# First-head opening: moving the parameter-row copies on the scalar engine to a later trip, with a matching wait added on the tensor engine

A Trainium2 kernel in raw Bass, reviewed for correctness before it was run.

## The reference

~~~python
import math
import jax, jax.numpy as jnp
from jax import lax
import numpy as np
D_MODEL = 2048
BATCH = 1
SEQ = 256
DEPTH = 2
DEC_BATCH = 8
DEC_SEQ = 8
PAST_LEN = 2048
PAGE_SIZE = 128
N_META = 16
N_EVEN = (DEPTH + 1) // 2
N_ODD = DEPTH // 2
D_A = D_MODEL // 2
H_A = 8
BS_A = D_A // H_A
CONV_A = 4
C_RG = 8.0
D_B = D_MODEL // 2
H_B = 8
DK_B = D_B // H_B
DV_B = D_B // H_B
CHUNK_B = 64
LB_FLOOR = 1e-30
D_C = D_MODEL // 2
GROUP_C = 16
G_C = D_C // GROUP_C
P_C = 64
D_FF = ((8 * D_MODEL // 3 + 127) // 128) * 128
CONV_F = 3
EPS = 1e-6
EVEN_SPLITS = (D_A, D_A, D_B, D_B, D_B, D_B)
EVEN_SPLIT_IDX = tuple(int(v) for v in np.cumsum(EVEN_SPLITS)[:-1])
kernel_name = "hybrid_rglru_hgrn2_s5_convffn_step"
F32 = jnp.float32
def rmsnorm(x, g):
    xf = x.astype(F32)
    y = xf * lax.rsqrt(jnp.mean(xf * xf, axis=-1, keepdims=True) + EPS)
    return (y * g.astype(F32)).astype(x.dtype)
def causal_dwconv(x, buf, w, b):
    width = w.shape[0]
    T = x.shape[1]
    xp = jnp.concatenate([buf.astype(x.dtype), x], axis=1)
    y = jnp.zeros_like(x) + b.astype(x.dtype)
    for k in range(width):
        y = y + w[k].astype(x.dtype) * xp[:, k:k + T]
    return y, xp[:, T:]
def linear_scan(a, b):
    def comb(l, r):
        al, bl = l
        ar, br = r
        return al * ar, ar * bl + br
    _, h = lax.associative_scan(comb, (a, b), axis=1)
    return h
def complex_scan(ar, ai, br, bi):
    def comb(l, r):
        a1r, a1i, b1r, b1i = l
        a2r, a2i, b2r, b2i = r
        return (a2r * a1r - a2i * a1i, a2r * a1i + a2i * a1r,
                a2r * b1r - a2i * b1i + b2r, a2r * b1i + a2i * b1r + b2i)
    _, _, sr, si = lax.associative_scan(comb, (ar, ai, br, bi), axis=1)
    return sr, si
def rg_lru(xc, h0, w_r, b_r, w_i, b_i, lam, reset_first):
    B_, T, _ = xc.shape
    xf = xc.astype(F32)
    xh = xf.reshape(B_, T, H_A, BS_A)
    r = jax.nn.sigmoid(jnp.einsum('bthi,hij->bthj', xh, w_r.astype(F32)) + b_r.astype(F32)).reshape(B_, T, D_A)
    ig = jax.nn.sigmoid(jnp.einsum('bthi,hij->bthj', xh, w_i.astype(F32)) + b_i.astype(F32)).reshape(B_, T, D_A)
    log_a = -C_RG * r * jax.nn.softplus(-lam.astype(F32))
    a = jnp.exp(log_a)
    mult = jnp.sqrt(-jnp.expm1(2.0 * log_a))
    if reset_first:
        mult = mult.at[:, 0].set(1.0)
    b = mult * ig * xf
    b = b.at[:, 0].add(a[:, 0] * h0.astype(F32))
    h = linear_scan(a, b)
    return h, h[:, -1]
def gla_chunk(S0, q, logf, k, v):
    C = q.shape[1]
    bcum = jnp.cumsum(logf, axis=1)
    causal = jnp.tril(jnp.ones((C, C), dtype=bool))[None, :, :, None, None]
    diff = bcum[:, :, None] - bcum[:, None, :]
    decay = jnp.where(causal, jnp.exp(jnp.where(causal, diff, 0.0)), 0.0)
    attn = jnp.einsum('bthk,btshk,bshk->bhts', q, decay, k)
    o = jnp.einsum('bhts,bshv->bthv', attn, v) + jnp.einsum('bthk,bhkv->bthv', q * jnp.exp(bcum), S0)
    b_end = bcum[:, -1]
    kd = k * jnp.exp(b_end[:, None] - bcum)
    S = jnp.exp(b_end)[..., None] * S0 + jnp.einsum('bshk,bshv->bhkv', kd, v)
    return S, o
def hgrn2(q, fz, v, g, S0, lb, gn, is_prompt):
    B_, T, _ = q.shape
    qf = q.astype(F32).reshape(B_, T, H_B, DK_B)
    fzf = fz.astype(F32).reshape(B_, T, H_B, DK_B)
    vf = v.astype(F32).reshape(B_, T, H_B, DV_B)
    lbh = jnp.clip(lb.astype(F32), 0.0, 1.0).reshape(H_B, DK_B)
    logf = jnp.logaddexp(jnp.log(jnp.maximum(lbh, LB_FLOOR)), jnp.log1p(-lbh) + jax.nn.log_sigmoid(fzf))
    k = (1.0 - lbh) * jax.nn.sigmoid(-fzf)
    if is_prompt:
        S, o_meta = gla_chunk(S0, qf[:, :N_META], logf[:, :N_META], k[:, :N_META], vf[:, :N_META])
        n = (T - N_META) // CHUNK_B
        def to_chunks(t):
            return t[:, N_META:].reshape(B_, n, CHUNK_B, H_B, t.shape[-1]).swapaxes(0, 1)
        def step(S_c, inp):
            return gla_chunk(S_c, *inp)
        S, o_c = lax.scan(step, S, (to_chunks(qf), to_chunks(logf), to_chunks(k), to_chunks(vf)))
        o_real = o_c.swapaxes(0, 1).reshape(B_, T - N_META, H_B, DV_B)
        o = jnp.concatenate([o_meta, o_real], axis=1)
    else:
        S, o = gla_chunk(S0, qf, logf, k, vf)
    o = o * lax.rsqrt(jnp.mean(o * o, axis=-1, keepdims=True) + EPS)
    o = o.reshape(B_, T, D_B) * gn.astype(F32) * jax.nn.silu(g.astype(F32))
    return o, S
def s5(u, s0_re, s0_im, lam_re, lam_im, log_dt, bmat_re, bmat_im, cmat_re, cmat_im, d_skip):
    B_, T, _ = u.shape
    uf = u.astype(F32).reshape(B_, T, G_C, GROUP_C)
    lr = lam_re.astype(F32)
    li = lam_im.astype(F32)
    dt = jnp.exp(log_dt.astype(F32))[:, None]
    mag = jnp.exp(lr * dt)
    ar = mag * jnp.cos(li * dt)
    ai = mag * jnp.sin(li * dt)
    den = lr * lr + li * li
    zr = ((ar - 1.0) * lr + ai * li) / den
    zi = (ai * lr - (ar - 1.0) * li) / den
    br_ = bmat_re.astype(F32)
    bi_ = bmat_im.astype(F32)
    bb_re = zr[..., None] * br_ - zi[..., None] * bi_
    bb_im = zr[..., None] * bi_ + zi[..., None] * br_
    xr = jnp.einsum('btgc,gpc->btgp', uf, bb_re)
    xi = jnp.einsum('btgc,gpc->btgp', uf, bb_im)
    s0r = s0_re.astype(F32)
    s0i = s0_im.astype(F32)
    xr = xr.at[:, 0].add(ar * s0r - ai * s0i)
    xi = xi.at[:, 0].add(ar * s0i + ai * s0r)
    sr, si = complex_scan(jnp.broadcast_to(ar, xr.shape), jnp.broadcast_to(ai, xr.shape), xr, xi)
    y = (jnp.einsum('btgp,gcp->btgc', sr, cmat_re.astype(F32))
         - jnp.einsum('btgp,gcp->btgc', si, cmat_im.astype(F32))
         + d_skip.astype(F32).reshape(G_C, GROUP_C) * uf)
    return y.reshape(B_, T, D_C), sr[:, -1], si[:, -1]
def conv_ffn(x, buf, g, w_up, w_gate, cw, cb, w_down):
    h = rmsnorm(x, g)
    up = h @ w_up.astype(x.dtype)
    upc, new_buf = causal_dwconv(up, buf, cw, cb)
    act = jax.nn.gelu(upc) * (h @ w_gate.astype(x.dtype))
    return x + act @ w_down.astype(x.dtype), new_buf
def trunk(x, a_conv, a_h, b_S, c_re, c_im, f_conv, is_prompt,
          g_mix, w_in_e, conv_a_w, conv_a_b, w_ra, b_ra, w_ia, b_ia, lam_a, lb_all, gn_b, w_out_e,
          w_in_c, lam_re, lam_im, log_dt, bmat_re, bmat_im, cmat_re, cmat_im, d_skip, w_glu_v, w_glu_g,
          g_ffn, w_up, w_gate, conv_f_w, conv_f_b, w_down, g_final):
    n_a_conv, n_a_h, n_b_S, n_c_re, n_c_im, n_f = [], [], [], [], [], []
    dt_ = x.dtype
    for l in range(DEPTH):
        h = rmsnorm(x, g_mix[l])
        if l % 2 == 0:
            i = l // 2
            z = h @ w_in_e[i].astype(dt_)
            xa, ga, q, fz, v, gb = jnp.split(z, EVEN_SPLIT_IDX, axis=-1)
            xc, nb = causal_dwconv(xa, a_conv[i], conv_a_w[i], conv_a_b[i])
            ha, hl = rg_lru(xc, a_h[i], w_ra[i], b_ra[i], w_ia[i], b_ia[i], lam_a[i], is_prompt)
            out_a = ha * jax.nn.gelu(ga.astype(F32))
            out_b, S = hgrn2(q, fz, v, gb, b_S[i].astype(F32), lb_all[i], gn_b[i], is_prompt)
            mix = jnp.concatenate([out_a, out_b], axis=-1).astype(dt_) @ w_out_e[i].astype(dt_)
            n_a_conv.append(nb)
            n_a_h.append(hl)
            n_b_S.append(S)
        else:
            j = l // 2
            u = h @ w_in_c[j].astype(dt_)
            y, sr, si = s5(u, c_re[j], c_im[j], lam_re[j], lam_im[j], log_dt[j],
                           bmat_re[j], bmat_im[j], cmat_re[j], cmat_im[j], d_skip[j])
            y = jax.nn.gelu(y).astype(dt_)
            mix = (y @ w_glu_v[j].astype(dt_)) * jax.nn.sigmoid(y @ w_glu_g[j].astype(dt_))
            n_c_re.append(sr)
            n_c_im.append(si)
        x = x + mix
        x, fb = conv_ffn(x, f_conv[l], g_ffn[l], w_up[l], w_gate[l], conv_f_w[l], conv_f_b[l], w_down[l])
        n_f.append(fb)
    y = rmsnorm(x, g_final)
    return (y, jnp.stack(n_a_conv), jnp.stack(n_a_h), jnp.stack(n_b_S),
            jnp.stack(n_c_re), jnp.stack(n_c_im), jnp.stack(n_f))
def setup_inputs(seed: int = 0) -> dict:
    key = jax.random.key(seed)
    ks = iter(jax.random.split(key, 64))
    def nrm(shape, scale):
        return scale * jax.random.normal(next(ks), shape, F32)
    u_a = jax.random.uniform(next(ks), (N_EVEN, D_A), F32, 0.9, 0.999)
    a_base = u_a ** (1.0 / C_RG)
    lam_a = jnp.log(a_base) - jnp.log1p(-a_base)
    lam_im = math.pi * jnp.arange(P_C, dtype=F32)[None, None, :] + nrm((N_ODD, G_C, P_C), 0.01)
    log_dt = jax.random.uniform(next(ks), (N_ODD, G_C), F32, math.log(0.001), math.log(0.1))
    return {
        "x_prompt": nrm((BATCH, SEQ, D_MODEL), 1.0),
        "x_sample": nrm((DEC_BATCH, DEC_SEQ, D_MODEL), 1.0),
        "state_a_conv": nrm((N_EVEN, DEC_BATCH, CONV_A - 1, D_A), 1.0),
        "state_a_h": nrm((N_EVEN, DEC_BATCH, D_A), 0.5),
        "state_b_S": nrm((N_EVEN, DEC_BATCH, H_B, DK_B, DV_B), 0.5),
        "state_c_re": nrm((N_ODD, DEC_BATCH, G_C, P_C), 0.3),
        "state_c_im": nrm((N_ODD, DEC_BATCH, G_C, P_C), 0.3),
        "state_ffn_conv": nrm((DEPTH, DEC_BATCH, CONV_F - 1, D_FF), 1.0),
        "meta_tokens": nrm((N_META, D_MODEL), 1.0),
        "g_mix": 1.0 + nrm((DEPTH, D_MODEL), 0.05),
        "w_in_e": nrm((N_EVEN, D_MODEL, sum(EVEN_SPLITS)), D_MODEL ** -0.5),
        "conv_a_w": nrm((N_EVEN, CONV_A, D_A), CONV_A ** -0.5),
        "conv_a_b": nrm((N_EVEN, D_A), 0.01),
        "w_ra": nrm((N_EVEN, H_A, BS_A, BS_A), BS_A ** -0.5),
        "b_ra": nrm((N_EVEN, H_A, BS_A), 0.01),
        "w_ia": nrm((N_EVEN, H_A, BS_A, BS_A), BS_A ** -0.5),
        "b_ia": nrm((N_EVEN, H_A, BS_A), 0.01),
        "lam_a": lam_a,
        "lb_logits": nrm((N_EVEN, D_B), 1.0),
        "gn_b": 1.0 + nrm((N_EVEN, D_B), 0.05),
        "w_out_e": nrm((N_EVEN, D_A + D_B, D_MODEL), (D_A + D_B) ** -0.5),
        "w_in_c": nrm((N_ODD, D_MODEL, D_C), D_MODEL ** -0.5),
        "lam_re": -0.5 + nrm((N_ODD, G_C, P_C), 0.01),
        "lam_im": lam_im,
        "log_dt": log_dt,
        "bmat_re": nrm((N_ODD, G_C, P_C, GROUP_C), (2 * GROUP_C) ** -0.5),
        "bmat_im": nrm((N_ODD, G_C, P_C, GROUP_C), (2 * GROUP_C) ** -0.5),
        "cmat_re": nrm((N_ODD, G_C, GROUP_C, P_C), P_C ** -0.5),
        "cmat_im": nrm((N_ODD, G_C, GROUP_C, P_C), P_C ** -0.5),
        "d_skip": nrm((N_ODD, D_C), 0.5),
        "w_glu_v": nrm((N_ODD, D_C, D_MODEL), D_C ** -0.5),
        "w_glu_g": nrm((N_ODD, D_C, D_MODEL), D_C ** -0.5),
        "g_ffn": 1.0 + nrm((DEPTH, D_MODEL), 0.05),
        "w_up": nrm((DEPTH, D_MODEL, D_FF), D_MODEL ** -0.5),
        "w_gate": nrm((DEPTH, D_MODEL, D_FF), D_MODEL ** -0.5),
        "conv_f_w": nrm((DEPTH, CONV_F, D_FF), CONV_F ** -0.5),
        "conv_f_b": nrm((DEPTH, D_FF), 0.01),
        "w_down": nrm((DEPTH, D_FF, D_MODEL), D_FF ** -0.5),
        "g_final": 1.0 + nrm((D_MODEL,), 0.05),
    }
def reference(x_prompt, x_sample, state_a_conv, state_a_h, state_b_S, state_c_re, state_c_im, state_ffn_conv,
              meta_tokens, g_mix, w_in_e, conv_a_w, conv_a_b, w_ra, b_ra, w_ia, b_ia, lam_a, lb_logits, gn_b,
              w_out_e, w_in_c, lam_re, lam_im, log_dt, bmat_re, bmat_im, cmat_re, cmat_im, d_skip,
              w_glu_v, w_glu_g, g_ffn, w_up, w_gate, conv_f_w, conv_f_b, w_down, g_final):
    sm = jax.nn.softmax(lb_logits.astype(F32), axis=0)
    lb_all = jnp.clip(jnp.cumsum(sm, axis=0) - sm[0:1], 0.0, 1.0)
    B_ = x_prompt.shape[0]
    dtp = x_prompt.dtype
    meta = jnp.broadcast_to(meta_tokens.astype(dtp)[None], (B_, N_META, D_MODEL))
    xp = jnp.concatenate([meta, x_prompt], axis=1)
    z_a_conv = jnp.zeros((N_EVEN, B_, CONV_A - 1, D_A), dtp)
    z_a_h = jnp.zeros((N_EVEN, B_, D_A), F32)
    z_b_S = jnp.zeros((N_EVEN, B_, H_B, DK_B, DV_B), F32)
    z_c = jnp.zeros((N_ODD, B_, G_C, P_C), F32)
    z_f = jnp.zeros((DEPTH, B_, CONV_F - 1, D_FF), dtp)
    yp, p_a_conv, p_a_h, p_b_S, p_c_re, p_c_im, p_f_conv = trunk(
        xp, z_a_conv, z_a_h, z_b_S, z_c, z_c, z_f, True,
        g_mix, w_in_e, conv_a_w, conv_a_b, w_ra, b_ra, w_ia, b_ia, lam_a, lb_all, gn_b, w_out_e,
        w_in_c, lam_re, lam_im, log_dt, bmat_re, bmat_im, cmat_re, cmat_im, d_skip, w_glu_v, w_glu_g,
        g_ffn, w_up, w_gate, conv_f_w, conv_f_b, w_down, g_final)
    y_prompt = yp[:, N_META:]
    y_sample, s_a_conv, s_a_h, s_b_S, s_c_re, s_c_im, s_f_conv = trunk(
        x_sample, state_a_conv, state_a_h, state_b_S, state_c_re, state_c_im, state_ffn_conv, False,
        g_mix, w_in_e, conv_a_w, conv_a_b, w_ra, b_ra, w_ia, b_ia, lam_a, lb_all, gn_b, w_out_e,
        w_in_c, lam_re, lam_im, log_dt, bmat_re, bmat_im, cmat_re, cmat_im, d_skip, w_glu_v, w_glu_g,
        g_ffn, w_up, w_gate, conv_f_w, conv_f_b, w_down, g_final)
    return (y_prompt, y_sample,
            p_a_conv, p_a_h, p_b_S, p_c_re, p_c_im, p_f_conv,
            s_a_conv, s_a_h, s_b_S, s_c_re, s_c_im, s_f_conv)
_drawn_inputs = setup_inputs
def setup_inputs(seed=0):
    import zlib
    import numpy as np
    out = dict(_drawn_inputs(seed))
    spreads = {}
    factors = {'b_ra': 25.39, 'b_ia': 8.0, 'lam_re': 16.402, 'conv_f_b': 7.998}
    for name, (base, spread) in spreads.items():
        noise = np.random.default_rng([zlib.crc32(name.encode()), seed]).standard_normal(out[name].shape)
        drawn = base * np.exp(spread * noise) if base else spread * noise
        out[name] = __import__('jax').numpy.asarray(drawn.astype(out[name].dtype))
    for name, factor in factors.items():
        out[name] = (out[name] * factor).astype(out[name].dtype)
    return out
~~~

## The kernel before

This version passed the check below.

Parts that the change does not touch are left out, as marked.

~~~python
import numpy as np
import concourse.bass as bass
from concourse import mybir
from contextlib import ExitStack
F32 = mybir.dt.float32
F32R = mybir.dt.float32r
U32 = mybir.dt.uint32
ALU = mybir.AluOpType
ACT = mybir.ActivationFunctionType
ds = bass.ds
P = 128
D = 2048
DC = D // P
META, SEQ = 16, 256
TP = META + SEQ
NS, LS = 8, 8
T = TP + NS * LS
DA = D // 2
HEADS = DA // P
FFC = 43
DFF = FFC * P
EPS = 1e-6
C_RG = 8.0
RING = 4
TILE_K = 8
TW = TILE_K * P
PARTS = [(0, 15), (15, 14), (29, 14)]
G5, C5, P5 = 64, 16, 64
PAIRS = G5 // 2
CH = 16
STEP = 4
BLK = 1 + CH + NS
XW = STEP * BLK
QUARTER = PAIRS // 4
DEAD = META - 2
PCH = TP // CH
LEVELS = (0, 1, 2, 4, 8, 16, 32, 64, 128, 256)
NLV = len(LEVELS)
LVR, LVT = 16, NLV + 1
LV_HALF = {5: 1, 6: 2, 7: 4, 8: 5, 9: 7, 10: 8}
LV_END = {4: 0, 6: 3, 8: 6, 10: 9}
FIRST_HALF = {5: 0, 6: 2, 7: 4, 8: 5, 9: 7, 10: 8}
FIRST_END = {5: 1, 6: 3, 8: 6, 10: 9}
DECAYS = {2: (0, 168), 4: (168, 84), 8: (252, 42), 16: (294, 17), 32: (311, 8), 64: (319, 4), 128: (323, 2)}
POOL_HEAD, DVE_HEAD = 9, 12
CREDIT = 4
X_BY_ACT = (0, 2, 4, 6)
ROUND_AFTER, SPLIT_AFTER = (9, 12), (9, 13)
BANK_CREDIT = 3
WOUT_BANK = (0, 1, 2, 4)
YS_RING, SPREAD_RING = 3, 3
BX_TURNED = [(0, 3), (1, 3), (2, 2), (3, 1)]
BX_COPIED = [(1, 0), (2, 0), (2, 3), (3, 2)]
POWERS = (1, 2, 3, 4, 8, 12, 16, 32, 48)
COL = {}
# ... lines 56 to 62 left out
PCOLS = _n
# ... lines 64 to 124 left out
STORES_A = len(conv_row_parts(216, 24)) + 2
STORES_F = len(conv_row_parts(774, 86))
STORES_C = 4
def build(nc, a, o):
    PH, _ = plan()
    ctx = ExitStack()
    with ctx:
        def sb(name, shape, dt=F32):
            return ctx.enter_context(nc.sbuf_tensor(name, shape, dt))
        def sem(name):
            return ctx.enter_context(nc.semaphore(name))
        X = sb("X", [P, DC, T])
# ... lines 137 to 174 left out
        XC, RT = union(14 * slot_bytes, ("XC", [P, T]), ("RT", [P, T]))
        UPW = 2 + TP + NS * (2 + LS)
# ... lines 177 to 203 left out
        CX, = union(at_f, ("CX", [P, 2, 8, P]))
        CTs5 = (CT1, CT2, CT3, CT4)
        GS, VT = union(at_u, ("GS", [P, T]), ("VT", [P, T]))
        yo, = union(at_h, ("yo", [P, 3, D]))
        yg, sql, rs3 = union(at_u, ("yg", [P, 2, T]), ("sql", [P, T]), ("rs3", [P, 3]))
        wide = [ctx.enter_context(nc.psum_tensor(f"banks{4 * i}", [P, 4, 512], F32)) for i in range(2)]
        bank = [wide[i // 4][:, i % 4, :] for i in range(8)]
        BA = (bank[3], bank[4])
        BM = (bank[5], bank[6])
        BO = bank[7]
        XB = bank[1:8]
        row_sets = {0: (bank[0], 0, 80), 5: (bank[0], 80, 88), 1: (bank[4], 0, 86), 2: (bank[4], 86, 86), 3: (bank[5], 0, 86),
                    4: (bank[5], 86, 86), 6: (bank[6], 0, 64), 7: (bank[6], 64, 96), 8: (bank[6], 160, 96)}
        TB = bank[4:8]
# ... lines 218 to 230 left out
        x_in = [sem(f"x_in{g}") for g in range(4)]
        rows_t, rows_c = sem("rows_t"), sem("rows_c")
        x_t, tok_sq, diag_made, x_kept = sem("x_t"), sem("tok_sq"), sem("diag_made"), sem("x_kept")
        ones_made = sem("ones_made")
# ... lines 235 to 308 left out
        EM_AT = {1: 0, 2: 168, 4: 252, 8: 294, 16: 311, 32: 319, 64: 323}
        XAs, CTs = padded(XA, 3 + TP, 3 + LS), padded(CT, 3 + TP, 3 + LS)
        UPs, CVs = padded(UP, 2 + TP, 2 + LS), padded(CV, 2 + TP, 2 + LS)
        OUT_T = (META, META + P, T - P)
        PIECES = [(t, slice(64 if t == 2 else 0, P), slice(c, c + D // 2)) for t in (0, 1, 2) for c in (0, D // 2)]
        NORMS = {"head": 0, "up00": 1, "win": 2, "up10": 3, "final": 4}
# ... lines 315 to 337 left out
        OF_B, OF_C = (0, 2), (2, 0)
        def take_x(copy, j):
            src = wide[(j + 1) % 2]
            dst = xs[:, :, 4 * j:4 * j + 4, :].rearrange("p r q x -> p q r x")
            x = src[:, :, 0:2 * XW].rearrange("p q (r x) -> p q r x", r=2)
            copy(dst[:, :, :, BLK:BLK + PCH], x[:, :, :, 0:PCH])
            copy(dst[:, :, :, 2 * BLK:XW], x[:, :, :, BLK:3 * BLK])
            return copy(dst[:, :, :, 0:BLK], x[:, :, :, 3 * BLK:XW])
        @block.sync
        def _(e):
            e.dma_start(ident[:], a["c_ident"]).then_inc(consts_in, 16)
            for g in range(3):
                x_columns(e, g, range(5))
            def load(ph, i, j, w, k0, kn, c):
                e.wait_ge(split, ph.tile(i, j) + 1)
                e.dma_start(raw[:, j % RING, 0:kn * P].rearrange("p (k n) -> p k n", k=kn),
                            w[k0 * P:(k0 + kn) * P, ds(c, P)].rearrange("(k p) n -> p k n", p=P)) \
                    .then_inc(landed[j % RING], 16)
            ph = ph_head = PH["head"]
            columns = [3 * DA, 2 * DA, 4 * DA, 0, 5 * DA, DA]
            for j in range(12):
                load(ph, 0, j, a["w_in_e"][0], 8 * (j % 2), 8, columns[j // 2])
                if j == 0:
                    x_columns(e, 3, range(5))
                if j == RING + 1:
                    e.dma_start(masks[:], a["c_masks"]).then_inc(rows_in, 16)
                    for q in (6, 7, 8, 1, 2, 3, 4):
                        load_rows(e, q, rows_in)
            with e.Fori(1, HEADS) as i:
                for j in range(12):
                    load(ph, i, j, a["w_in_e"][0], 8 * (j % 2), 8, (i + 1) * P + (columns[j // 2] - P))
            for t in range(8):
                load(PH["wout"], t // 4, t % 4, a["w_out_e"][0], 8 * (t // 4), 8, t % 4 * P)
            with e.Fori(2, 8) as i:
                for j in range(4):
                    load(PH["wout"], i, j, a["w_out_e"][0], 8 * (j % 2), 8, i * (2 * P) + (j // 2) * P)
            def ffn(l):
                for p, (f0, n) in enumerate(PARTS):
                    with e.Fori(0, n) as i:
                        for j in range(4):
                            load(PH[f"up{l}{p}"], i, j, a["w_up" if j < 2 else "w_gate"][l], 8 * (j % 2), 8, i * P + f0 * P)
                    with e.Fori(0, 8) as i:
                        for j in range(4):
                            k0, kn = halves(n)[j // 2]
                            load(PH[f"down{l}{p}"], i, j, a["w_down"][l], f0 + k0, kn, i * (2 * P) + j % 2 * P)
            ffn(0)
            with e.Fori(0, 4) as i:
                for j in range(4):
                    load(PH["win"], i, j, a["w_in_c"][0], 8 * (j % 2), 8, i * (2 * P) + (j // 2) * P)
            with e.Fori(0, 8) as i:
                for j in range(4):
                    load(PH["glu"], i, j, a["w_glu_v" if j % 2 == 0 else "w_glu_g"][0], 0, 8, i * (2 * P) + (j // 2) * P)
            ffn(1)
            yp, ys = o["y_prompt"][0], o["y_sample"].rearrange("s t d -> (s t) d")
            for n, (done, k) in enumerate(((by_dve, 0), (by_act, 2), (by_dve, 1), (by_act, 3), (by_dve, 4), (by_act, 5))):
                t, rowsl, cols = PIECES[k]
                e.wait_ge(done, n // 2 + 1)
                e.dma_start(ys[:, cols] if t == 2 else yp[t * P:(t + 1) * P, cols], yo[rowsl, t, cols]).then_inc(out_dma, 16)
        @block.scalar
        def _(e):
            sc = nc.scalar
            def round_tile(ph, i, j):
                e.wait_ge(landed[j % RING], (ph.slot_use(i, j) + 1) * 16)
                e.wait_ge(used, ph.tile(i, j) + 1 + RING)
                sc.activation(wh[:, j % RING, :], raw[:, j % RING, :], ACT.Copy).then_inc(rounded, 1)
            def hi_of_x(ph, i, r, g, c):
                e.wait_ge(evac, ph.group(i, r) + 1 + BANK_CREDIT)
                sc.activation(part(h, c, 0), one(X, c), ACT.Copy, scale=prm[:, ds(c + g, 1)]).then_inc(h_hi, 1)
            def norm_root(n):
                e.wait_ge(ms_inv, n + 1)
                sc.activation(rs[:], rs[:], ACT.Sqrt).then_inc(rstd, 1)
            load_rows(e, 0, gains_in)
            load_rows(e, 5, head_rows_in)
            def row_columns(turned, qs):
                (b, at, _), n = row_sets[qs[0]], sum(row_sets[q][2] for q in qs)
                c0 = (0, 80, 166, 252, 338, 424, 512, 576, 672)[qs[0]]
                e.wait_ge(rows_t, turned)
                sc.activation(prm[:, c0:c0 + n], b[:, at:at + n], ACT.Copy).then_inc(rows_c, 1)
            def round_first(j):
                e.wait_ge(landed[j], 16)
                sc.activation(wh[:, j, :], raw[:, j, :], ACT.Copy).then_inc(rounded, 1)
            def token_squares(t):
                n = (P, P, T - 2 * P)[t]
                sc.activation(sqj[0:n, t, :], xin[0:n, t, :], ACT.Square, accum_out=tsq[0:n, t:t + 1]).then_inc(tok_sq, 1)
            row_columns(1, (0,))
            e.wait_ge(rows_c, 1)
            for c in range(DC):
                e.wait_ge(x_t, c + 1)
                if c in X_BY_ACT:
                    sc.activation(X[:, c, :], XB[c % 7][:, 0:T], ACT.Copy)
                sc.activation(h[:, c, 0, :], XB[c % 7][:, 0:T], ACT.Copy, scale=col("g_mix", c)).then_inc(h_hi, 1)
                if c == 9:
                    row_columns(2, (5,))
                if c in ROUND_AFTER:
                    round_first(ROUND_AFTER.index(c))
            e.wait_ge(used, RING)
            e.wait_ge(masks_made, 1)
            for g in range(4):
                e.wait_ge(x_in[g], 80)
            round_first(2)
            round_first(3)
            token_squares(0)
            def opening(j):
                if j == 1:
                    token_squares(1)
                    token_squares(2)
                    e.wait_ge(ms_inv, 1)
                    sc.activation(tsq[:], tsq[:], ACT.Sqrt).then_inc(rstd, 1)
                if j == 2:
                    for turned, qs in ((4, (1, 2)), (6, (3, 4)), (9, (6, 7, 8))):
                        row_columns(turned, qs)
                    e.wait_ge(lam_v, 1)
                    sc.activation(tiny[:, 4, :], tiny[:, 3, :], ACT.Exp, scale=-1.0)
                    sc.activation(tiny[:, 6, :], tiny[:, 5, :], ACT.Exp).then_inc(lam_a, 1)
            ph = ph_head = PH["head"]
            def head(i, ended):
                n = i + 1
                for j in range(12):
                    round_tile(ph, i, j)
                    if ended:
                        end_of(i - 1, j)
                    else:
                        opening(j)
                    if ended and j == 0:
                        output_taken(i - 1)
                    if j == (1 if ended else 2):
                        e.wait_ge(evac, ph.group(i, 0) + 1 + BANK_CREDIT)
                        sc.activation(FM[:], FZ[:], ACT.Sigmoid).then_inc(sg, 1)
                        sc.activation(K[:, 0:T], FZ[:], ACT.Sigmoid, scale=-1.0).then_inc(sk, 1)
                    if j == 7:
                        e.wait_ge(conv_in, n)
                        sc.activation(CT[:, 0:360], XA[:, 3:363], ACT.Identity, scale=dcol("conv_a_w", i, 24),
                                      bias=dcol("conv_a_b", i)).then_inc(ct, 1)
                    if j == 8:
                        e.wait_ge(vt, n)
                        sc.activation(TV[:, 0:2, :], BO[:, 0:256].rearrange("p (a n) -> p a n", a=2), ACT.Copy)
                        sc.activation(TV[0:80, 2, :], BO[0:80, 256:384], ACT.Copy).then_inc(tv_copied, 1)
                    if j == 9:
                        e.wait_ge(evac, ph.group(i, 4) + 1 + BANK_CREDIT)
                        sc.activation(SB[:], GB[:], ACT.Sigmoid).then_inc(sbg, 1)
                    if j == 10:
                        e.wait_ge(gates, n)
                        sc.activation(RT[:], BM[0][:, 0:T], ACT.Sigmoid, bias=dcol("b_ra", i))
                        sc.activation(IG[:], BM[1][:, 0:T], ACT.Sigmoid, bias=dcol("b_ia", i)).then_inc(gates_read, 1)
                        e.wait_ge(gates_read, n)
                        sc.activation(AA[:], RT[:], ACT.Exp, scale=tiny[:, 0, ds(i, 1)]).then_inc(aa, 1)
                        sc.activation(CT[:, 0:T], RT[:], ACT.Tanh, scale=tiny[:, 0, ds(i, 1)]).then_inc(th, 1)
                    if j == 11:
                        e.wait_ge(t_in, n)
                        sc.activation(RT[:], RT[:], ACT.Sqrt, scale=-1.0).then_inc(mu, 1)
                        e.wait_ge(past_read, n)
                        sc.activation(OT.rearrange("p r v -> p (r v)"), BO[:, 0:2 * P], ACT.Copy).then_inc(past_copied_out, 1)
            def keys_taken(i):
                e.wait_ge(kt, i + 1)
                sc.activation(TK[:, 0:2, :], BM[0][:, 0:256].rearrange("p (a n) -> p a n", a=2), ACT.Copy)
                sc.activation(TK[0:80, 2, :], BM[0][0:80, 256:384], ACT.Copy).then_inc(tk_copied, 1)
            def gate_made(i):
                e.wait_ge(evac, ph_head.group(i, 5) + 1 + BANK_CREDIT)
                sc.activation(GA[:], GA[:], ACT.Gelu_apprx_tanh).then_inc(ga, 1)
            def states_stored(i):
                e.wait_ge(s_done, i * NS + 2 * NS)
                e.wait_ge(sr_copied, i + 1)
                e.dma_start(o["p_b_S"][0, 0, ds(i, 1)].rearrange("a k v -> k (a v)"), SR[:]).then_inc(s_out, 16)
                e.dma_start(o["s_b_S"][0, :, ds(i, 1)].rearrange("s a k v -> k s (a v)"), SS[:]).then_inc(s_out, 16)
            def output_taken(i):
                e.wait_ge(inter, i + 2)
                sc.activation(OB[:], BO[:, 0:T], ACT.Copy)
                sc.activation(W[:], BO[:, 0:T], ACT.Square).then_inc(oo, 1)
            def end_of(i, j):
                n = i + 1
                if j == 0:
                    keys_taken(i)
                    gate_made(i)
                if j == 1:
                    e.wait_ge(u_ready, i * 3 + 3)
                    e.wait_ge(s_out, i * 32 + 16)
                    sc.activation(SR[:], BA[0][:, 0:P], ACT.Copy).then_inc(sr_copied, 1)
                if j == 2:
                    e.wait_ge(oa, n)
                    sc.activation(part(act, i * 2, 0), HH[:], ACT.Copy).then_inc(act_hi, 1)
                if j == 5:
                    e.wait_ge(oinv, n)
                    sc.activation(SB[:], SB[:], ACT.Sqrt).then_inc(osq, 1)
                if j == 6:
                    e.wait_ge(ob, n)
                    sc.activation(part(act, i * 2 + 1, 0), OB[:], ACT.Copy).then_inc(act_hi, 1)
                    if not isinstance(i, int):
                        states_stored(i)
            head(0, False)
            with e.Fori(1, HEADS) as i:
                head(i, True)
            first = PH["wout"]
            for t, stages in enumerate(((2,), (5,), (6,), (1,), (), (), (), ())):
                if t == 0:
                    gate_made(HEADS - 1)
                if t == 1:
                    keys_taken(HEADS - 1)
                    output_taken(HEADS - 1)
                for j in stages:
                    end_of(HEADS - 1, j)
                if t == 4:
                    states_stored(HEADS - 1)
                round_tile(first, t // 4, t % 4)
                if t >= 4:
                    hi_of_x(first, (t - 4) // 2, t % 2, COL["g_ffn"], t - 4)
            ph = PH["wout"]
            def wout(i):
                for j in range(4):
                    round_tile(ph, i, j)
                    if j % 2:
                        hi_of_x(ph, i, j // 2, COL["g_ffn"], i * 2 + j // 2)
            def store_rows(src, parts, dst_p, dst_s):
                for q, r0, n, whose, to in parts:
                    dst = dst_p if whose == "p" else dst_s
                    e.dma_start(dst[to:to + n], src[r0:r0 + n, q, :]).then_inc(out_dma, 16)
            def past_copied(l, qs):
                for q in qs:
# ... lines 555 to 579 left out
            def to_tokens(ph, i, j):
                r = j % 2
                if j >= 2:
                    e.wait_ge(evac, ph.group(i, r) + 1 + BANK_CREDIT)
                    e.wait_ge(y_t, i * 2 + (r + 1))
                    sc.activation(yg[:, r, :], one(X, i * 2 + r), ACT.Copy, scale=prm[:, ds(i * 2 + (COL["g_final"] + r), 1)]).then_inc(yg_done, 1)
                elif not (isinstance(i, int) and i == 0):
                    e.wait_ge(y_t, i * 2 + (r + 1))
                    sc.activation(yo[:, :, ds(i * (2 * P) + (r - 2) * P, P)], bank[2 + r][:, 0:3 * P].rearrange("p (t n) -> p t n", t=3), ACT.Copy) \
                        .then_inc(y_c, 1)
            def ffn(l, gnext):
                for p, (f0, n) in enumerate(PARTS):
# ... lines 592 to 615 left out
                    def down(i):
                        for j in range(4):
                            round_tile(ph, i, j)
                            if last and gnext is not None and j >= 2:
                                hi_of_x(ph, i, j - 2, gnext, i * 2 + j - 2)
                            if last and gnext is None:
# ... lines 622 to 727 left out
            def glu(i):
                for j in range(4):
                    if j % 2:
                        e.wait_ge(used, ph.tile(i, j) + 1 + CREDIT)
# ... lines 732 to 921 left out
        def _(e):
            v = nc.vector
            st = Steps(e, dchain)
            def split_tile(ph, i, j):
                e.wait_ge(rounded, ph.tile(i, j) + 1 + RING)
                v.tensor_tensor(wl[:, j % RING, :], raw[:, j % RING, :], wh[:, j % RING, :].bitcast(F32), ALU.subtract) \
                    .then_inc(split, 1)
            def multiplied(ph, i, j):
                e.wait_ge(used, ph.tile(i, j) + 1 + CREDIT)
# ... lines 931 to 971 left out
            for c in range(DC):
                e.wait_ge(h_hi, c + 1)
                if c < 9 and c not in X_BY_ACT:
                    keep(c)
                v.scalar_tensor_tensor(out=h[:, c, 1, :], in0=XB[c % 7][:, 0:T], scalar=col("g_mix", c),
# ... lines 977 to 996 left out
            def bounds_begun():
                e.wait_ge(rows_c, 2)
                st.then(v.scalar_tensor_tensor(out=tiny[:, 3, :], in0=lam, scalar=-1.0, in1=lam, op0=ALU.mult, op1=ALU.max))
                v.tensor_tensor(tiny[:, 5, :], lb, lb, ALU.subtract).then_inc(lam_v, 1)
# ... lines 1001 to 1032 left out
            def take(i, dst, r):
                multiplied(ph, i, 2 * r + 1)
                v.tensor_tensor(dst, bank[ph.bank(r)][:, 0:T], rs[:], ALU.mult).then_inc(evac, 1)
                e.wait_ge(evac, ph.group(i, r) + 1 + BANK_CREDIT)
            def head(i, ended):
                n = i + 1
                def level(s):
# ... lines 1040 to 1061 left out
                def scaled_keys():
                    e.wait_ge(sk, n)
                    st.then(v.tensor_scalar(FM[:], FM[:], tiny[:, 2, ds(i, 1)], tiny[:, 1, ds(i, 1)], ALU.mult, ALU.add))
                    v.tensor_scalar(K[:, 0:T], K[:, 0:T], tiny[:, 2, ds(i, 1)], None, ALU.mult).then_inc(gated, 1)
                at_half, at_end = (LV_HALF, LV_END) if ended else (FIRST_HALF, FIRST_END)
                for j in range(12):
                    if ended and j == 0:
                        end_of(i - 1, -1)
                    if j == 2 and ended:
                        scaled_keys()
                    if j in at_half and j != 8:
                        level(at_half[j])
                    split_tile(ph, i, j)
                    if j in at_end:
                        level(at_end[j])
                    if j == 1 and not ended:
                        norm_made()
                        bounds_begun()
                        e.wait_ge(ms_done, 1)
                        st.then(v.tensor_copy(rs[:], BO[:, 0:T]))
                    if j == 2 and not ended:
                        bounds_made()
                        take(i, Q[:], 1)
                        scaled_keys()
                    if j in (4, 5, 6, 8) and not ended:
                        decay_rates((4, 5, 6, 8).index(j))
                    if ended:
                        end_of(i - 1, j)
                    if j == 1:
                        take(i, FZ[:], 0)
                    if j == 3 and ended:
                        take(i, Q[:], 1)
                    if j == 5:
# ... lines 1095 to 1172 left out
            def low_of_sum(i, r, g, norm):
                if g is not None:
                    lo_of_x(i * 2 + r, g, i * 2 + (norm * DC + r + 1))
            first = PH["wout"]
# ... lines 1177 to 1196 left out
            R = lambda k: r5[:, k, :]
# ... lines 1198 to 1405 left out
            def spread(u):
# ... lines 1407 to 1410 left out
                S = lambda r: SCt[:, r, q, 0:CH].unsqueeze(2).to_broadcast(full)
                A = lambda plane: AP5[:, plane, 3:6, q].rearrange("p i q -> p q i").unsqueeze(3).to_broadcast(full)
# ... lines 1413 to 1449 left out
            e.wait_ge(y_c, DC + 2)
            for k in (0, 1, 4):
                t, rowsl, cols = PIECES[k]
                v.tensor_scalar(yo[rowsl, t, cols], yo[rowsl, t, cols], rs3[rowsl, t:t + 1], None, ALU.mult).then_inc(by_dve, 1)
        @block.tensor
        def _(e):
            pe = nc.tensor
            def tile(ph, i, j, kn, x, b, first, last, halfway=None, t0=0, before_last=None):
                e.wait_ge(split, ph.tile(i, j) + 1 + CREDIT)
                slot, out = j % RING, bank[b][:, t0:T]
                for k in range(kn):
                    if before_last is not None and k == kn - 1:
                        before_last()
                    hi, lo = (half[:, t0:T] for half in x(k))
                    whi, wlo = wh[:, slot, k * P:(k + 1) * P], wl[:, slot, k * P:(k + 1) * P]
                    pe.matmul(out, whi, hi, start=first and k == 0, stop=False)
                    pe.matmul(out, whi, lo, start=False, stop=False)
                    ins = pe.matmul(out, wlo, hi, start=False, stop=last and k == kn - 1)
                    if halfway is not None and k == kn // 2 - 1:
                        halfway()
                ins.then_inc(used, 1)
            def free(ph, i, r):
                e.wait_ge(evac, ph.group(i, r) + (1 + BANK_CREDIT - ph.banks))
            def from_h(k0):
                return lambda k: (h[:, k0 + k, 0, :], h[:, k0 + k, 1, :])
            def from_act(k0):
                return lambda k: (act[:, k0 + k, 0, :], act[:, k0 + k, 1, :])
            def mean_squares(n):
                e.wait_ge(ssq_added, n * DC)
                pe.matmul(BO[:, 0:T], ones[:], ssq[:], start=True, stop=True).then_inc(ms_done, 1)
            def token_factors():
                e.wait_ge(diag_made, 1)
                e.wait_ge(masks_made, 1)
                for t, n in enumerate((P, P, T - 2 * P)):
                    ins = pe.matmul(BO[:, t * P:t * P + n], ones[0:n, :], DG[0:n, t, 0:n], start=True, stop=True)
                ins.then_inc(ms_done, 1)
            def rows_turned(q):
                b, c0, w = row_sets[q]
                pe.transpose(b[:, c0:c0 + w], rows[0:w, q, :], ident[0:w, 0:w]).then_inc(rows_t, 1)
            def turned(c):
                if c % 4 == 0:
                    e.wait_ge(x_in[c // 4], 80)
                if c >= 7:
                    e.wait_ge(h_lo, c - 6)
                for t in range(3):
                    n = (P, P, T - 2 * P)[t]
                    ins = pe.transpose(XB[c % 7][:, t * P:t * P + n], xin[0:n, t, c * P:(c + 1) * P], ident[0:n, 0:n])
                ins.then_inc(x_t, 1)
            def first_h(k0):
                def x(k):
                    e.wait_ge(h_lo, k0 + k + 1)
                    return h[:, k0 + k, 0, :], h[:, k0 + k, 1, :]
                return x
            e.wait_ge(ones_made, 1)
            for k in range(14):
                pe.matmul(BO[:, 0:P], ones[:], ones[:], start=True, stop=True)
            e.wait_ge(consts_in, 16)
            e.wait_ge(gains_in, 48)
            rows_turned(0)
            for k in range(12):
                pe.matmul(BO[:, 0:P], ones[:], ones[:], start=True, stop=True)
            for c in range(DC):
                turned(c)
                if c == 7:
                    e.wait_ge(rows_c, 1)
                    for k in range(6):
                        pe.matmul(bank[0][:, 0:P], ones[:], ones[:], start=True, stop=True)
                if c == 11:
                    e.wait_ge(head_rows_in, 8 * 16)
                    e.wait_ge(rows_c, 1)
                    rows_turned(5)
            e.wait_ge(rows_c, 2)
            ph = ph_head = PH["head"]
            def level(i, s):
                h, out = LEVELS[s], BA[s % 2]
                if s == 0:
                    e.wait_ge(evac, ph_head.group(i, 1) + 1 + BANK_CREDIT)
                    e.wait_ge(gated, i + 1)
                else:
                    e.wait_ge(lv_ready, i * LVR + min(2 * s - 1, LVR))
                if s >= 2:
                    e.wait_ge(lv_taken, i * LVT + s)
                key = lambda k: K[:, k * P:(k + 1) * P]
                if h == 0:
                    for k, w in enumerate((P, P, T - 2 * P)):
                        ins = pe.matmul(out[:, k * P:k * P + w], key(k), Q[:, k * P:k * P + w], start=True, stop=True)
                elif h < P:
                    for k in range(3 if h <= 8 else 2):
                        w = min(P, level_cols(h) - k * P)
                        ins = pe.matmul(out[:, k * P // 2:(k * P + w) // 2].rearrange("p (b w) -> p b w", w=h), key(k),
                                        halves_of(QF[:, k * P:k * P + w], h, 1), start=True, stop=True)
                elif h == P:
                    ins = pe.matmul(out[:, 0:P], key(0), QF[:, P:2 * P], start=True, stop=True)
                else:
                    for k in range(2):
                        ins = pe.matmul(out[:, k * CH:(k + 1) * CH], key(k), QF[:, 2 * P:TP], start=True, stop=True)
                ins.then_inc(lv_done, 1)
            def head(i, ended):
                n = i + 1
                at_half, at_end = (LV_HALF, LV_END) if ended else (FIRST_HALF, FIRST_END)
                for j in range(12):
                    if j % 2 == 0:
                        free(ph, i, j // 2)
                    if not ended and j == 2:
                        e.wait_ge(x_kept, 1)
                    half = None
                    x = from_h if ended or j > 1 else first_h
                    if j in at_half:
                        half = lambda: level(i, at_half[j])
                    elif j == 0 and ended:
                        half = lambda: keys_turned(i - 1)
                    tile(ph, i, j, 8, x(8 * (j % 2)), ph.bank(j // 2), j % 2 == 0, j % 2 == 1, half)
                    if not ended and j == 3:
                        e.wait_ge(x_kept, 7)
                        token_factors()
                        e.wait_ge(rows_in, 8 * 16)
                        for q in (1, 2, 3, 4, 6, 7, 8):
                            rows_turned(q)
                    if j in at_end:
                        level(i, at_end[j])
                    if j == 10:
                        past_states(i)
                    if ended:
                        end_of(i - 1, j)
                    if j == 7:
                        if ended:
                            e.wait_ge(oinv, i)
                        e.wait_ge(evac, ph.group(i, 2) + 1 + BANK_CREDIT)
                        for k in range(3):
                            w = min(P, T - k * P)
                            ins = pe.transpose(BO[0:w, k * P:(k + 1) * P], V[:, k * P:k * P + w], ident[:])
                        ins.then_inc(vt, 1)
                    if j == 9:
                        e.wait_ge(xc, n)
                        e.wait_ge(wr_in, n * 32)
                        pe.matmul(BM[0][:, 0:T], WR[:, 0, :], XC[:], start=True, stop=True)
                        pe.matmul(BM[1][:, 0:T], WR[:, 1, :], XC[:], start=True, stop=True).then_inc(gates, 1)
            def past_states(i):
                e.wait_ge(tv_copied, i + 1)
                e.wait_ge(ss_in, (i + 1) * 16)
                for r in range(2):
                    for q in range(4):
                        c0 = TP + r * 4 * LS
                        ins = pe.matmul(BO[32 * q:32 * q + 32, r * P:(r + 1) * P], QF[:, c0:c0 + 4 * LS], SS[:, 4 * r + q, :],
                                        start=True, stop=True)
                ins.then_inc(past_read, 1)
            def keys_turned(i):
                e.wait_ge(ks_end, i + 1)
                e.wait_ge(gates_read, i + 1)
                for k in range(3):
                    w = min(P, T - k * P)
                    ins = pe.transpose(BM[0][0:w, k * P:(k + 1) * P], K[:, k * P:k * P + w], ident[:])
                ins.then_inc(kt, 1)
            def end_of(i, j):
                n = i + 1
                if j == 0:
                    e.wait_ge(lv_taken, n * LVT)
                    e.wait_ge(tv_copied, n)
                    e.wait_ge(past_copied_out, n)
                    pe.matmul(BO[:, 0:P], TV[:, 0, :], AT[:, 0:P], start=True, stop=True)
                    pe.matmul(BO[:, P:2 * P], TV[:, 0, :], AX[:, 0:P], start=True, stop=False)
                    pe.matmul(BO[:, P:2 * P], TV[:, 1, :], AT[:, P:2 * P], start=False, stop=True)
                    pe.matmul(BO[:, 2 * P:T], TV[0:80, 2, :], AT[0:80, 2 * P:T], start=True, stop=False)
                    for k in range(2):
                        pe.matmul(BO[:, 2 * P:TP], TV[:, k, :], AX[:, P + k * CH:P + (k + 1) * CH], start=False, stop=False)
                    for r in range(2):
                        c0 = TP + r * 4 * LS
                        ins = pe.matmul(BO[:, c0:c0 + 4 * LS], OT[:, r, :], SEL[:], start=False, stop=r == 1)
                    ins.then_inc(inter, 1)
                if j == 1:
                    e.wait_ge(tk_copied, n)
                    e.wait_ge(tvm, n)
                    e.wait_ge(oo, n)
                    if isinstance(i, int):
                        e.wait_ge(oinv, n)
                    for k, rn in enumerate((P, P, CH)):
                        pe.matmul(BA[0][:, 0:P], TK[0:rn, k, :], TV[0:rn, k, :], start=k == 0, stop=k == 2)
                    for out, r0, rn, m0, mn in ((BM[0], 0, 32, 0, 2), (BM[1], 32, 32, 0, 4), (BO, 64, 16, 2, 2)):
                        ins = pe.matmul(out[:, 0:mn * P], TK[r0:r0 + rn, 2, :],
                                        TVM[r0:r0 + rn, m0:m0 + mn, :].rearrange("p m v -> p (m v)"), start=True, stop=True)
                        ins.then_inc(u_ready, 1)
                if j == 3:
                    e.wait_ge(sr_copied, n)
                if j == 5:
                    e.wait_ge(oo, n)
                    if not isinstance(i, int):
                        e.wait_ge(s_done, n * NS + NS)
                    pe.matmul(BO[:, 0:T], ones[:], W[:], start=True, stop=True).then_inc(oms, 1)
            head(0, False)
            with e.Fori(1, HEADS) as i:
                head(i, True)
            def mixed(half):
                return lambda k: (act[:, 2 * k + half, 0, :], act[:, 2 * k + half, 1, :])
            def channel(k, t):
                hi, lo = mixed(0)(k)
                whi, wlo = wh[:, t, k * P:(k + 1) * P], wl[:, t, k * P:(k + 1) * P]
                pe.matmul(bank[WOUT_BANK[t]][:, 0:T], whi, hi, start=k == 0, stop=False)
                pe.matmul(bank[WOUT_BANK[t]][:, 0:T], whi, lo, start=False, stop=False)
                return pe.matmul(bank[WOUT_BANK[t]][:, 0:T], wlo, hi, start=False, stop=False)
            def early(ph, t, then):
                e.wait_ge(split, ph.tile(0, t) + 1 + CREDIT)
                for k in range(HEADS - 1):
                    channel(k, t)
                    if k == 3:
                        then(HEADS - 1)
            def last_of(ph, t):
                channel(HEADS - 1, t).then_inc(used, 1)
            ph = PH["wout"]
            e.wait_ge(evac, ph.group(0, 0) + BANK_CREDIT - 2)
            early(ph, 0, keys_turned)
            e.wait_ge(evac, ph.group(0, 0) + BANK_CREDIT - 1)
# ... lines 1661 to 1742 left out
            def ffn(l):
                split_h = DC * (2 if l == 0 else 4)
                for p, (f0, n) in enumerate(PARTS):
# ... lines 1746 to 1762 left out
                    def down(i):
                        for j in range(4):
# ... lines 1765 to 1770 left out
                            if l == 0 and p == 1 and isinstance(i, int):
                                poles(i, j)
                            if l == 1 and p == len(PARTS) - 1 and j < 2 and not (isinstance(i, int) and i == 0):
                                to_tokens(i, j)
                    if p < len(PARTS) - 1:
# ... lines 1776 to 1823 left out
            YB = lambda k: bank[(4 + k) % 8]
# ... lines 1825 to 1883 left out
_INS = ["x_prompt", "x_sample", "state_a_conv", "state_a_h", "state_b_S", "state_c_re", "state_c_im", "state_ffn_conv",
# ... lines 1885 to 1887 left out
_OUTS = [("y_prompt", (1, SEQ, D)), ("y_sample", (NS, LS, D))] + [
# ... lines 1889 to 1891 left out
def kernel(**inputs):
# ... lines 1893 to 1901 left out
    a = {n: nc.dram_tensor(f"in_{n}", x.shape, mybir.dt.from_np(x.dtype), kind="ExternalInput").ap() for n, x in arrays.items()}
    o = {n: nc.dram_tensor(f"out_{n}", shape, F32, kind="ExternalOutput").ap() for n, shape in _OUTS}
# ... lines 1904 to 1907 left out
~~~

## The change

In the first head, the scalar engine copied the remaining turned parameter rows out of PSUM before the exponentials that raise `lam_a` and the forget-gate sigmoids, so those stood behind rows that nothing needs yet. The change does the exponentials and sigmoids on trip 2 and copies the rows on trip 3. The old order also kept the tensor engine off the banks holding the turned rows, so the tensor engine now waits for all five row copies before tile 5.

~~~diff
--- before.py
+++ after.py
@@ -442,11 +442,12 @@
                     token_squares(1)
                     token_squares(2)
                     e.wait_ge(ms_inv, 1)
                     sc.activation(tsq[:], tsq[:], ACT.Sqrt).then_inc(rstd, 1)
-                if j == 2:
+                if j == 3:
                     for turned, qs in ((4, (1, 2)), (6, (3, 4)), (9, (6, 7, 8))):
                         row_columns(turned, qs)
+                if j == 2:
                     e.wait_ge(lam_v, 1)
                     sc.activation(tiny[:, 4, :], tiny[:, 3, :], ACT.Exp, scale=-1.0)
                     sc.activation(tiny[:, 6, :], tiny[:, 5, :], ACT.Exp).then_inc(lam_a, 1)
             ph = ph_head = PH["head"]
@@ -1551,8 +1552,10 @@
                     if j % 2 == 0:
                         free(ph, i, j // 2)
                     if not ended and j == 2:
                         e.wait_ge(x_kept, 1)
+                    if not ended and j == 5:
+                        e.wait_ge(rows_c, 5)
                     half = None
                     x = from_h if ended or j > 1 else first_h
                     if j in at_half:
                         half = lambda: level(i, at_half[j])
~~~

## The check

The check is the build for the chip, then a run in the instruction-level simulator with its race detector on. The run must end, and the outputs must be finite and agree with the reference within bounds. The ways it can end:

A. it passes
B. a data race: two accesses to the same memory (SBUF, PSUM or DRAM) that nothing orders, a PSUM bank conflict among them
C. a semaphore race: a wait that different increments can meet, or an increment or clear that is not ordered with a wait and can change what the wait sees
D. deadlock or hang: instructions wait on each other for ever, whether the build finds the cycle, the simulator stops, or the run times out
E. NaN or inf turns up in an output or on the way
F. wrong values: finite, but they differ from the reference by more than the check allows
G. a read of memory that was never written or still holds another tile's data, or an access out of bounds
H. the build refuses the kernel: no space, an operand or instruction that the hardware rules do not allow, or a check of the builder such as low-precision accumulation
I. the chip stops the program with an error

## The review, before the run

**What the old order gave.** `row_columns` for sets 1–4 and 6–8 ran in `opening(2)`, ahead of `lam_a`, `sg` and `sk`. Anything that waited on those semaphores was therefore also ordered behind the row copies. That cover is now gone, so each user has to be checked again.

**PSUM banks 4, 5 and 6 (main risk).**
- PE writes them in `rows_turned(q)` after tile 3. ACT reads them in `row_columns`.
- The next PE writers in head 0 follow from `FIRST_HALF = {5: 0, 6: 2, ...}` and `FIRST_END = {5: 1, ...}`. Level 0 at the middle of tile 5 goes to `BA[0]`, bank 3. Level 1 at the end of tile 5 goes to `BA[1]`, bank 4, which holds sets 1 and 2.
- The gates write `BM`, banks 5 and 6, at j == 9.
- Previously level 0 waited `gated`, which waited `sk`, which followed the copies. Now `sk` precedes them, and level 1 could overwrite bank 4.
- The new `e.wait_ge(rows_c, 5)` stands before tile 5, so it precedes all of these writers in PE order. Tile 4 writes one of the projection banks, not banks 4–6.

**Count of `rows_c`.** Set 0 gives 1 and set 5 gives 2. The groups `(1, 2)`, `(3, 4)`, `(6, 7, 8)` give 3, 4 and 5. All visible increments are on ACT, so 5 means exactly that the last copy is done. `rows_t` reaches 2 before the head and 9 after the seven late transposes, matching 4, 6 and 9.

**Deadlock.**
- PE at j == 5 needs ACT `opening(3)`. That needs `round_tile(3)`, which waits for `used` from tile 3 and for its raw slot.
- The opening rounds four tiles first, so `round_tile(j)` appears to prepare tile j + 4. Tile 7's load needs only the split of tile 3.
- ACT trip 2 waits `lam_v` and the FZ evacuation, both on DVE trip 1. DVE trip 1 waits `ms_done`, which PE signals in `token_factors` after tile 3.
- Tiles 4 and 5 need `split_tile(0)` and `split_tile(1)`, neither behind the moved copies.
- Nothing on the path to `rows_c` = 5 needs PE tile 4 or later, so there is no cycle.

**Readers of the copied columns in `prm`.**
- `bounds_begun` waits `rows_c` 2 and uses `lam` and `lb`, whose columns were available at that count before the edit.
- The earliest DVE step that might read later columns is `decay_rates(0)` at j == 4. It follows `split_tile(4)`, which waits `rounded` ≥ 9. That increment comes from `round_tile(4)`, after `opening(3)` on ACT.
- The code already relies on a later ACT increment covering earlier ACT work, as with `RT` under `gates_read`. The FFN columns are read much later.

**The `masks` load.** It shares `rows_in` with the late rows, and PE waits `8 * 16` before the transposes. Any level result that used masks would follow `lv_done`, hence that wait. A hidden mask reader that starts from `gated` alone would be exposed; the visible level structure gives no sign of one.

**Buffers written earlier now.** `FM`, `K` and `Q` can now be written while PE still reads `rows`. The FZ evacuation orders them only behind `token_factors`, not behind `rows_turned`. This is safe unless `rows` shares bytes with one of those buffers through `union`, and those lines are left out. `FZ` was already written without that order in the passing version. Except slot 14, where `XC` and `RT` lie, the `act` slots stay idle until head 1, so they are a natural place for opening scratch. **This deserves the least trust.**

**Safe.**
- `tiny` planes 3 to 6 keep their `lam_v` and `lam_a` handshakes.
- `DG` and BO keep their order through `ms_done`.
- Later heads are untouched, because both edits are limited to `not ended`.
- Arithmetic, shapes and dtypes are unchanged.

Chances: A 82%, B 10%, C 1%, D 2%, E 1%, F 2%, G 1%, H 0.5%, I 0.5%.

Forecast: A.

## The result

The version passed the check. It also gave the right result on a Trainium2 chip.

## An earlier try

An earlier version of this change failed with a data race:

~~~text
PsumBankConflict: PSUM bank conflict (core 0): PE WRITE(banks4) and the earlier Activation READ(banks4) both use PSUM bank 4, partitions 0-31, and nothing orders them: the earlier instruction is Activation instruction #50 and engine PE is only synchronized with Activation instructions through #48. Two engines may not access one 2048-byte PSUM bank within the same 32-partition quadrant at the same time, reads included and whether or not their bytes overlap (here partitions 0-127 on Activation and 0-127 on PE): the bank is one single-ported RAM per partition and the hardware does not arbitrate. On trn2 the NEFF runs to completion and NRT reports TRAINIUM_NC_ERROR_TYPE_PSUM_COLLISION (NRT_EXEC_COMPLETED_WITH_ERR, code 1004), a colliding read can return corrupted data and a colliding Activation or DVE write is mostly dropped; measured for every pairing of a PE write, an Activation read or write and a DVE read or write in one block, clean across quadrants and across banks. Order the two with a semaphore wait, or put them on different banks. (neuron-cc's scheduler fences such pairs, in a pass concourse does not run; Tile serializes the accesses to each PSUM bank.)
[cut]
~~~

From that version to this one:

~~~diff
--- before.py
+++ after.py
@@ -1547,18 +1547,20 @@
                 ins.then_inc(lv_done, 1)
             def head(i, ended):
                 n = i + 1
                 at_half, at_end = (LV_HALF, LV_END) if ended else (FIRST_HALF, FIRST_END)
                 for j in range(12):
                     if j % 2 == 0:
                         free(ph, i, j // 2)
                     if not ended and j == 2:
                         e.wait_ge(x_kept, 1)
+                    if not ended and j == 5:
+                        e.wait_ge(rows_c, 5)
                     half = None
                     x = from_h if ended or j > 1 else first_h
                     if j in at_half:
                         half = lambda: level(i, at_half[j])
                     elif j == 0 and ended:
                         half = lambda: keys_turned(i - 1)
                     tile(ph, i, j, 8, x(8 * (j % 2)), ph.bank(j // 2), j % 2 == 0, j % 2 == 1, half)
                     if not ended and j == 3:
                         e.wait_ge(x_kept, 7)
~~~

## Which parts matter

Each of these was run through the same check:

- the change without its part at lines 446 to 449 (from `if j == 2:`) of the kernel before: passed the check
- the change without its part at lines 1555 to 1555 (from `half = None`) of the kernel before: failed with a data race ("PsumBankConflict: PSUM bank conflict (core 0): PE WRITE(banks4) and the earlier Activation READ(banks4) both use PSUM bank 4, partitions 0-31, and nothing orders them: the earlier instruction is Activation instruction #50 and engine PE is only synchronized with Activation instructions through #48. Two engines may not access one 2048-byte PSUM bank within the same 32-partition quadrant at the same time, reads included and whether or not their bytes overlap (here partitions 0-127 on Activation and 0-127 on PE): the bank is one single-ported RAM per partiti")

## Why

**Bank 4 is the decisive place.** Row sets 1 and 2 are turned into `bank[4]` (`1: (bank[4], 0, 86), 2: (bank[4], 86, 86)`), and the scalar engine reads them in `row_columns`. The first later writer of that bank in the code shown is level 1 of the first head. `FIRST_END = {5: 1, ...}` puts it at the end of tile 5, and `BA[s % 2]` with s = 1 is `bank[4]`.

**What ordered them before.** The tensor engine reaches level 0 only after `e.wait_ge(gated, i + 1)`. `gated` follows `e.wait_ge(sk, n)` on the vector engine. The sigmoid that raises `sk` stood behind the row copies in scalar trip 2, so `gated` also proved the bank had been read. Nothing in its name says so.

**What the move removed.** With the copies in `if j == 3`, `sk` rises before them. In scalar order, the sigmoid that raises `sk` is followed by the activation of `round_tile` in trip 3, then by the copy of sets 1 and 2. That is three activations in a row. The tool says the read is #50 and the tensor engine is synchronized only through #48. The gap of two fits this order if waits carry no number of their own; the absolute numbers cannot be counted from the printed code.

**What restores it.** `e.wait_ge(rows_c, 5)` stands before tile 5, and so before levels 0 and 1. Set 0 raises the semaphore to 1, set 5 to 2, and the three groups `(1, 2)`, `(3, 4)`, `(6, 7, 8)` to 5. The earlier try without the wait failed with a PSUM bank conflict on bank 4. The run with only the wait left out failed with the same conflict. The kernel before, with the old order and no wait, passed, so it is the move that makes the wait needed. The old order with the wait added passed too.

**Why the wait does not hang.**
- In tensor-engine order, tile 3 and the late `rows_turned` come first, then tile 4, then the wait.
- Scalar trip 3 waits `used` at 3 + 1 + 4 = 8, which the waits elsewhere make tile 3. It then waits `rows_t` at 4, 6 and 9, which the seven transposes after tile 3 raise from 2.
- Those transposes need `rows_in`, whose loads the sync engine issues after load 5. Load 5 waits `split` at 6. `load` and `tile` together imply a starting credit of 4, so this is an opening split.
- No step here needs tile 5.

**Readers of the copied columns.** `bounds_begun` asks only for `e.wait_ge(rows_c, 2)`, which the move does not touch. `decay_rates(0)` comes after `split_tile(4)`, which waits `rounded` at 9. `round_tile(4)` raises it, after the copies in scalar order.

**Small slips, not run.** The same wait at `j == 6` would come after level 1 and leave the conflict. A target of 2 would already be met before the head begins and would order nothing.

**Not settled.** The text does not name the writing instruction beyond the bank; level 1 is read from the code. Banks 5 and 6 are next written, in the code shown, by the gates after tile 9. Tile 8 waits `split` at 13, which with the starting credit and four opening splits is `split_tile(4)`; that waits `rounded` at 9, behind the copies in scalar order. So those banks appear ordered without the new wait, but no run tests them apart. Whether the buffers written earlier share bytes with `rows` cannot be read from the printed lines; the detector reported nothing. No run above gives a time for the reordering.

## On a chip

The version also gave the right result on a Trainium2 chip, so for that run the values are settled; whether the move saves time is not, and nothing shown measures it. For the version without the wait, the Trainium skill's page "PSUM — Partial Sum Buffer" says a collision raises an error, and that a read near the edge of the overlap can return wrong data even without one, so a clean chip run would not have proved it safe.

## The review in hindsight

The forecast was right. The deciding step was to ask which orderings had rested on the old place of the copies: "Previously level 0 waited `gated`, which waited `sk`, which followed the copies. Now `sk` precedes them, and level 1 could overwrite bank 4." That is the conflict on bank 4 which the earlier try and the run without the wait reported. The review then closed it by counting `rows_c` to 5 and placing the wait ahead of levels 0 and 1.

There is a real gap. The deadlock part says "Nothing on the path to `rows_c` = 5 needs PE tile 4 or later" without following `rows_in`. The late transposes wait for loads that the sync engine issues behind load 5 (`if j == RING + 1:`). `e.wait_ge(split, ph.tile(i, j) + 1)` in `load` closes that leg with an opening split. The conclusion stands, but that part of the path was not shown.

The place named as deserving the least trust, shared bytes with `rows`, gave no report in the run. The doubt came from lines left out above and was a fair one to keep.

## What to carry to other kernels

When work is moved later on one engine, list every semaphore that engine raised after it in the old order: each may have been proving to another engine that the moved work was done. For PSUM, find the next access by another engine, read or write, to every bank the moved reads touch, and check what orders it after them; where nothing else does, order the two with a semaphore wait, such as one on the reads' own semaphore with the final count worked out, or put them on different banks. Then trace what raises that count, DMA legs included, and check that none of it stands behind the new wait.
